# A change to a kernel

A Trainium2 kernel in Tile for eight cores. Each change is traced through the code before it is run; then its result is given, and at the end why.

## The inputs

From the reference program:

~~~python
D_MODEL = 2048
BATCH = 1
SEQ = 256
DEPTH = 2
CONV_CH = 512
CONV_K = 31
SC_CH = 512
SC_K = 3
N_HEADS = 12
HEAD_DIM = 64
ATT_W = N_HEADS * HEAD_DIM
DIL_GROUPS = ((128, 1), (512, 4), (2048, 16))
HEADS_PER_GROUP = N_HEADS // len(DIL_GROUPS)
ATT_OUT = HEADS_PER_GROUP * HEAD_DIM
Q_BLOCK = 64
N_BRANCH = 3
D_FF = -(-8 * D_MODEL // (3 * 256)) * 256
N_IN = 2 * CONV_CH + 3 * SC_CH + 3 * ATT_W + N_BRANCH * D_MODEL
NORM_EPS = 1e-6
LN_EPS = 1e-5
NEG = -1e30
kernel_name = "hybrid_gated_conformer_shortconv_dilated_alibi_encoder"
_drawn_inputs = setup_float32
def setup_float32(seed: int = 0) -> dict:
    key = jax.random.key(0)
    ks = jax.random.split(key, 20)
    def nrm(k, shape, fan_in):
        return jax.random.normal(k, shape, jnp.float32) * (fan_in ** -0.5)
    def gain(k, shape):
        return 1.0 + 0.02 * jax.random.normal(k, shape, jnp.float32)
    def small(k, shape):
        return 0.02 * jax.random.normal(k, shape, jnp.float32)
    return {
        "x": jax.random.normal(ks[0], (BATCH, SEQ, D_MODEL), jnp.float32),
        "norm1_g": gain(ks[1], (DEPTH, D_MODEL)),
        "w_in": nrm(ks[2], (DEPTH, D_MODEL, N_IN), D_MODEL),
        "b_gate": small(ks[3], (DEPTH, N_BRANCH * D_MODEL)),
        "conv_a_w": nrm(ks[4], (DEPTH, CONV_K, CONV_CH), CONV_K),
        "conv_a_b": small(ks[5], (DEPTH, CONV_CH)),
        "ln_a_g": gain(ks[6], (DEPTH, CONV_CH)),
        "ln_a_b": small(ks[7], (DEPTH, CONV_CH)),
        "w_a_out": nrm(ks[8], (DEPTH, CONV_CH, D_MODEL), CONV_CH),
        "conv_b_w": nrm(ks[9], (DEPTH, SC_K, SC_CH), SC_K),
        "w_b_out": nrm(ks[10], (DEPTH, SC_CH, D_MODEL), SC_CH),
        "w_c_out": nrm(ks[11], (DEPTH, ATT_OUT, D_MODEL), ATT_OUT),
        "w_o": nrm(ks[12], (DEPTH, D_MODEL, D_MODEL), D_MODEL),
        "norm2_g": gain(ks[13], (DEPTH, D_MODEL)),
        "w_ffn_gate": nrm(ks[14], (DEPTH, D_MODEL, D_FF), D_MODEL),
        "w_ffn_up": nrm(ks[15], (DEPTH, D_MODEL, D_FF), D_MODEL),
        "w_ffn_down": nrm(ks[16], (DEPTH, D_FF, D_MODEL), D_FF),
        "final_g": gain(ks[17], (D_MODEL,)),
    }
def setup_float32(seed=0):
    import zlib
    import numpy as np
    out = dict(_drawn_inputs(seed))
    spreads = {}
    factors = {'b_gate': 8.0,
     'conv_a_b': 3.246,
     'ln_a_g': 5.185,
     'ln_a_b': 6.511,
     'norm2_g': 3.019,
     'final_g': 2.826}
    for name, (base, spread) in spreads.items():
        noise = np.random.default_rng([zlib.crc32(name.encode()), seed]).standard_normal(out[name].shape)
        drawn = base * np.exp(spread * noise) if base else spread * noise
        out[name] = __import__('jax').numpy.asarray(drawn.astype(out[name].dtype))
    for name, factor in factors.items():
        out[name] = (out[name] * factor).astype(out[name].dtype)
    return out
def setup_inputs():
    return {k: jnp.asarray(v).astype(jnp.bfloat16) for k, v in setup_float32(0).items()}
~~~

## The kernel

This version passes the check below. Parts that the changes do not touch are left out, as marked.

~~~python
import numpy as np
import concourse.bass as bass
from concourse import mybir
BF = mybir.dt.bfloat16
F32 = mybir.dt.float32
AF = mybir.ActivationFunctionType
OP = mybir.AluOpType
AX = mybir.AxisListType
G8 = [list(range(8))]
D, S, DFF = 2048, 256, 5632
NH, HD = 12, 64
NEG = -1e30
INFLIGHT = 3
def input_shard_spec():
    return {}
def _tables():
    slopes = (2.0 ** (-8.0 * np.arange(1, NH + 1) / NH)).astype(np.float32)
    bias = np.full((8, 128, 512), NEG, np.float32)
    blk = np.zeros((8, 128, 2), np.float32)
    sel = np.zeros((8, 128, 256), np.float32)
    msk = np.zeros((8, 128, 1), np.float32)
    i = np.arange(128)
    for r in range(8):
        j, par = r // 2, r % 2
        tq = 2 * i + par
        for col, g, kp in ((0, 0, par), (1, 0, 1 - par), (2, 1, par), (3, 2, par)):
            tk = 2 * i + kp
            dist = np.abs(tq[:, None] - tk[None, :])
            dil = (1, 4, 16)[g]
            ok = (dist % dil == 0) & (dist // dil <= 64)
            b = np.where(ok, -slopes[g * 4 + j] * dist.astype(np.float32), np.float32(NEG))
            bias[r, :, col * 128 : col * 128 + 128] = b
        blk[r, :64, par] = 1.0
        blk[r, 64:, 1 - par] = 1.0
        top = 0 if par == 0 else 1
        sel[r, :, top * 128 : top * 128 + 64] = 1.0
        sel[r, :, (1 - top) * 128 + 64 : (1 - top) * 128 + 128] = 1.0
        msk[r, :64, 0] = 1.0 if par == 0 else 0.0
        msk[r, 64:, 0] = 0.0 if par == 0 else 1.0
    const = np.concatenate([blk, sel, msk, bias], axis=2)
    return const.astype(np.float32)
PACE = {0: {'EE1': 1, 'EE2': 2, 'st': 1, 'br1': 1, 'br2': 2, 'br0': 2, 'm0': 0, 'm1': 1, 'm2': 0, 'x': (1, 1, 1, 7), 'sx': 0,
            'f0': 2, 'f1': 2, 'f2': 1, 'f3': 0, 'f4': 0, 'f5': 3, 'd0': 1, 'd1': 3, 'sd': 1},
        1: {'EE1': 2, 'EE2': 2, 'st': 2, 'br1': 1, 'br2': 1, 'br0': 1, 'm0': 0, 'm1': 1, 'm2': 0, 'x': (1, 1, 1, 7), 'sx': 0,
            'f0': 5, 'f1': 0, 'f2': 0, 'f3': 0, 'f4': 0, 'f5': 0}}
def kernel(tc, ins, outs):
    nc = tc.nc
    out = outs[0]
    V, A, P, T = nc.vector, nc.scalar, nc.gpsimd, nc.tensor
    pid = nc.partition_id()
    par = pid % 2
    j = pid // 2
    q4 = pid // 4
    ctab = nc.inline_tensor(_tables(), name="ctab")
    itab = nc.inline_tensor(np.eye(128, dtype=np.float32), name="itab")
    import contextlib
    es = contextlib.ExitStack()
    cst = es.enter_context(tc.sbuf_pool(name="cst", bufs=1))
    wp = es.enter_context(tc.sbuf_pool(name="wp", bufs=1))
    sb = es.enter_context(tc.sbuf_pool(name="sb", bufs=1))
    rot = es.enter_context(tc.sbuf_pool(name="rot", bufs=2))
    ps = es.enter_context(tc.psum_pool(name="ps", bufs=1))
    es.enter_context(tc.manual_schedule(engines={mybir.EngineType.PE, mybir.EngineType.SP, mybir.EngineType.DVE, mybir.EngineType.Activation, mybir.EngineType.Pool}))
    def mmps(name="mm"):
        return ps.tile([128, 512], F32, name=name, tag="mm", bufs=5)
    def aux(name="aux", dt=F32, w=512):
        return ps.tile([128, w], dt, name=name, tag="aux", bufs=3)
    loads, smalls, LQ = [], [], []
    def wload(o, i, gate=None):
        ins_ = nc.sync.dma_start(out=o, in_=i)
        dep = mybir.DependencyInfo(mybir.DependencyClass.Sync, mybir.DependencyReason.DATA)
        if gate is not None:
            tc.add_manual_dep(ins_.ins, gate.ins.name, dep, reason="pace")
        if len(loads) >= INFLIGHT + 5:
            tc.add_manual_dep(ins_.ins, loads[-INFLIGHT].ins.name, dep, reason="pace")
        loads.append(ins_)
        for _ in range(min(3, len(smalls))):
            o_, i_ = smalls.pop(0)
            nc.sync.dma_start(out=o_, in_=i_)
    def pump(n, gate=None):
        for i in range(n):
            LQ.pop(0)(gate if i == 0 else None)
    def small(o, i):
        smalls.append((o, i))
    warm = cst.tile([128, 1], F32, name="warm")
    V.memset(warm[:], 0.0)
    identf = cst.tile([128, 128], F32, name="identf")
    A.dma_start(out=identf[:], in_=itab[:, :])
    prmA_ = cst.tile([34, 144], BF, name="prmA")
    prmA = prmA_[:, 0:128]
    A.dma_start(out=prmA[0:16, :], in_=ins["norm1_g"][0].rearrange("(k p) -> k p", p=128))
    A.activation(warm[:], warm[:], AF.Tanh)
    warmw = sb.tile([128, 256], BF, name="warmw", tag="fT0")
    V.memset(warmw[:], 0.0)
    warmp = mmps("warmp")
    for i in range(15):
        T.matmul(warmp[:, 0:256], lhsT=warmw[:, 0:128], rhs=warmw[:], start=True, stop=True)
    prmB_ = cst.tile([74, 144], BF, name="prmB")
    prmB = prmB_[:, 0:128]
    choff = par * 256 + j * 64
    def dup(row0, n, src):
        nc.sync.dma_start(prmB[row0 : row0 + n, :].rearrange("r (o c) -> r o c", o=2),
              src.rearrange("r (o c) -> r o c", o=1).to_broadcast([n, 2, 64]))
    ct = cst.tile([128, 259], F32, name="ct")
    blk = ct[:, 0:2]
    selE, selO = ct[:, 2:130], ct[:, 130:258]
    mskp = ct[:, 258:259]
    small(prmA[16:18, :], ins["norm1_g"][1].rearrange("(k p) -> k p", p=128)[bass.ds(pid * 2, 2), :])
    for l in range(2):
        small(prmA[18 + 2 * l : 20 + 2 * l, :], ins["norm2_g"][l].rearrange("(k p) -> k p", p=128)[bass.ds(pid * 2, 2), :])
    for l in range(2):
        for b in range(3):
            r0 = 22 + 6 * l + 2 * b
            small(prmA[r0 : r0 + 2, :], ins["b_gate"][l].rearrange("(k p) -> k p", p=128)[bass.ds(pid * 2 + 16 * b, 2), :])
    xt = [sb.tile([128, D], BF, name=f"xt{p_}", tag=f"mT{p_}") for p_ in range(2)]
    xv = ins["x"][0].rearrange("(t two) d -> two t d", two=2)
    xo_t = sb.tile([128, 2, 256], BF, name="xo_t", tag="xs")
    for p_ in range(2):
        A.dma_start(out=xo_t[:, p_, :], in_=xv[p_][:, bass.ds(pid * 256, 256)])
    fgb = cst.tile([128, 256], BF, name="fgb")
    small(fgb[:], ins["final_g"][bass.ds(pid * 256, 256)].rearrange("(o n) -> o n", o=1).to_broadcast([128, 256]))
    abias_t = cst.tile([128, 512], F32, name="abias_t")
    small(abias_t[:], ctab[bass.ds(pid, 1), :, 259:771].rearrange("o p f -> p (o f)"))
    abias = abias_t[:]
    def load_x(c0, c1):
        for p_ in range(2):
            wload(xt[p_][:, c0:c1], xv[p_][:, c0:c1])
    def wview(w):
        return w.rearrange("(r h p) n -> h p r n", h=2, p=128)
    u_off = [pid * 256 + q4 * 1536, 3584 + pid * 256 - q4 * 3072, 1024 + pid * 128 + q4 * 3072]
    u_w = [256, 256, 128]
    own = bass.ds(pid * 256, 256)
    WU = {}
    def load_u(l, u, s_, gate=None):
        t = wp.tile([128, 8, u_w[u]], BF, name=f"wu{u}{s_}", tag=f"wu{u}{s_}")
        kv = ins["w_in"][l].rearrange("(k p) n -> p k n", p=128)
        ksl = slice(8 * s_, 8 * s_ + 8) if l == 0 else slice(s_, 16, 2)
        wload(t[:], kv[:, ksl, bass.ds(u_off[u], u_w[u])], gate)
        WU[(u, s_)] = t
    WG, WB, WO, WF, WD = {}, {}, {}, {}, {}
    def queue(o_fn, i):
        LQ.append(lambda gate: wload(o_fn(), i, gate))
    def load_g(l, b):
        wi = wview(ins["w_in"][l])
        for h in range(2):
            def mk(h=h):
                WG[(b, h)] = wp.tile([128, 8, 256], BF, name=f"wg{b}{h}", tag=f"wg{b}{h}")
                return WG[(b, h)][:]
            queue(mk, wi[h][:, :, bass.ds(4864 + b * 2048 + pid * 256, 256)])
    def load_br(l, put):
        for nm, key in (("w_b_out", "b"), ("w_c_out", "c"), ("w_a_out", "a")):
            t = wp.tile([128, 4, 256], BF, name=f"w{key}", tag=f"w{key}")
            for R in range(8):
                row = 64 * (R // 2) + (256 * (R % 2) if key != "c" else 0)
                put(t[16 * R : 16 * R + 16, :, :], ins[nm][l][row : row + 64, own].rearrange("(c t) n -> c t n", t=4))
            WB[key] = t
    def load_o(l):
        wo = wview(ins["w_o"][l])
        for h in range(2):
            def mk(h=h):
                WO[h] = wp.tile([128, 8, 256], BF, name=f"wo{h}", tag=f"wo{h}")
                return WO[h][:]
            queue(mk, wo[h][:, :, own])
    def load_up(l):
        gv, uv = wview(ins["w_ffn_gate"][l]), wview(ins["w_ffn_up"][l])
        for h in range(2):
            def mk(h=h):
                WF[(0, h)] = wp.tile([128, 2, 8, 256], BF, name=f"wf{h}", tag=f"wf{h}")
                return WF[(0, h)][:, 0]
            queue(mk, gv[h][:, :, bass.ds(pid * 704, 256)])
            queue(lambda h=h: WF[(0, h)][:, 1], uv[h][:, :, bass.ds(pid * 704, 256)])
        for h in range(2):
            for r in (0, 4):
                def mk(h=h, r=r):
                    if r == 0:
                        WF[(1, h)] = wp.tile([128, 8, 896], BF, name=f"wr{h}", tag=f"wr{h}")
                    return WF[(1, h)][:, r : r + 4, 0:448]
                queue(mk, gv[h][:, r : r + 4, bass.ds(pid * 704 + 256, 448)])
                queue(lambda h=h, r=r: WF[(1, h)][:, r : r + 4, 512:896], uv[h][:, r : r + 4, bass.ds(pid * 704 + 256, 384)])
        for h in range(2):
            queue(lambda h=h: WF[(1, h)][:, :, 448:512], uv[h][:, :, bass.ds(pid * 704 + 640, 64)])
    def load_d(l):
        dv = ins["w_ffn_down"][l].rearrange("(r k) n -> k r n", r=8)
        for i in range(5):
            def mk(i=i):
                WD[i] = wp.tile([128, 8, 256], BF, name=f"wd{i}", tag=("wg20", "wg21", "wg10", "wg11", "wg00")[i])
                return WD[i][:]
            queue(mk, dv[128 * i : 128 * i + 128][:, :, own])
    def load_d5(l):
        t5 = wp.tile([128, 4, 256], BF, name="wd5", tag="wd5")
        for R in range(8):
            A.dma_start(out=t5[16 * R : 16 * R + 16, :, :], in_=ins["w_ffn_down"][l][704 * R + 640 : 704 * R + 704, own].rearrange("(c t) n -> c t n", t=4))
        WD[5] = t5
    def load_w(l, order):
        for b in order:
            load_g(l, b)
        load_o(l)
        load_up(l)
        load_d(l)
    hold, smalls = smalls, []
# ... lines 201 to 203 left out
    load_u(0, 1, 0)
    dup(0, 62, ins["conv_a_w"].rearrange("l k c -> (l k) c")[:, bass.ds(choff, 64)])
    dup(62, 6, ins["conv_b_w"].rearrange("l k c -> (l k) c")[:, bass.ds(choff, 64)])
    for q_, nm in enumerate(("conv_a_b", "ln_a_g", "ln_a_b")):
        dup(68 + 2 * q_, 2, ins[nm][:, bass.ds(choff, 64)])
    nc.sync.dma_start(ct[:], ctab[bass.ds(pid, 1), :, 0:259].rearrange("o p f -> p (o f)"))
    load_u(0, 0, 1)
    smalls.extend(hold)
    load_u(0, 1, 1)
    load_u(0, 2, 0)
# ... lines 214 to 217 left out
    ident = cst.tile([128, 128], BF, name="ident")
    V.tensor_copy(ident[:], identf[:])
    onesf = cst.tile([128, 128], F32, name="onesf")
    V.memset(onesf[:], 1.0)
    mhalf = cst.tile([128, 2], F32, name="mhalf")
    V.memset(mhalf[:], -0.5)
    Apad = [cst.tile([128, 144], BF, name=f"Apad{i}") for i in range(2)]
    Bpad = [cst.tile([128, 144], BF, name=f"Bpad{i}") for i in range(2)]
    for t in Apad + Bpad:
        V.memset(t[:], 0.0)
    snd_o = cst.tile([64, 2, 128], BF, name="snd_o")
    V.memset(snd_o[:], 0.0)
    pa0 = aux("pa0", BF, 512)
    T.transpose(pa0[:, 0:16], prmA[0:16, :], ident[0:16, 0:16])
    g10 = cst.tile([128, 16], F32, name="g10")
    V.tensor_copy(g10[:], pa0[:, 0:16])
    xT = [sb.tile([128, 8, 256], BF, name=f"xT{h}", tag=f"xTa{h}") for h in range(2)]
    def prep(kts):
        for kt in kts:
            tp = aux("tp", BF, 512)
            for p_ in range(2):
                T.transpose(tp[:, p_ * 128 : p_ * 128 + 128], xt[p_][:, kt * 128 : kt * 128 + 128], ident[:])
            if kt % 2:
                A.activation(xT[kt % 2][:, kt // 2, :], tp[:, 0:256], AF.Copy, scale=g10[:, kt : kt + 1])
            else:
                V.tensor_scalar(xT[kt % 2][:, kt // 2, :], tp[:, 0:256], g10[:, kt : kt + 1], None, OP.mult)
    xown = sb.tile([128, 2, 256], F32, name="xown")
    pA = cst.tile([128, 34], F32, name="pA")
    pB = cst.tile([128, 74], F32, name="pB")
    bgh = cst.tile([128, 12], F32, name="bgh")
    g2h = cst.tile([128, 4], F32, name="g2h")
    def params_b():
        pb = aux("pb", BF, 512)
        T.transpose(pb[:, 0:74], prmB, ident[0:74, 0:74])
        V.tensor_copy(pB[:], pb[:, 0:74])
    def params_a():
        pa = aux("pa", BF, 1024)
        T.transpose(pa[:, 512:546], prmA[0:34, :], ident[0:34, 0:34])
        for mt in range(2):
            for p_ in range(2):
                T.transpose(pa[:, mt * 256 + p_ * 128 : mt * 256 + p_ * 128 + 128], xo_t[:, p_, mt * 128 : mt * 128 + 128], ident[:])
        def copy_out():
            V.tensor_copy(pA[:], pa[:, 512:546])
            V.tensor_scalar(bgh[:], pA[:, 22:34], 0.5, None, OP.mult)
            V.tensor_scalar(g2h[:], pA[:, 18:22], 0.5, None, OP.mult)
            A.activation(xown[:].rearrange("p a b -> p (a b)"), pa[:, 0:512], AF.Copy)
        return copy_out
    def layer_params(l):
        Vp = rot.tile([128, 18], F32, name="Vp")
# ... lines 267 to 269 left out
        cf = rot.tile([128, 36], F32, name="cf")
        dlt = rot.tile([128, 17], F32, name="dlt")
# ... lines 272 to 277 left out
        vb = rot.tile([128, 4], F32, name="vb")
        V.memset(vb[:], 0.0)
        V.tensor_copy(vb[:, 1:3], Wb[:, 0:3:2])
        db = rot.tile([128, 3], F32, name="db")
        V.tensor_tensor(db[:], vb[:, 1:4], vb[:, 0:3], OP.subtract)
        V.scalar_tensor_tensor(cf[:, 33:36], db[:], mskp, vb[:, 0:3], OP.mult, OP.add)
        dg = cst.tile([128, 36, 128], BF, name=f"diag{l}", tag="diag", bufs=1)
        def diags(idx, eng=V):
            for i in idx:
                if eng is A:
                    A.activation(dg[:, i, :], ident[:], AF.Copy, scale=cf[:, i : i + 1])
                else:
                    V.tensor_scalar(dg[:, i, :], ident[:], cf[:, i : i + 1], None, OP.mult)
        lnh = cst.tile([128, 2], F32, name=f"lnh{l}")
        V.tensor_scalar(lnh[:, 0:1], pB[:, 70 + l : 71 + l], 0.5, None, OP.mult)
        V.tensor_scalar(lnh[:, 1:2], pB[:, 72 + l : 73 + l], 0.5, None, OP.mult)
        return dg, lnh, pB[:, 68 + l : 69 + l], diags
    def rstd_bcast(tot, nm):
        return rstd_mm(rstd_pow(tot, nm), nm)
    def rstd_pow(tot, nm):
        ms = rot.tile([128, 2], F32, name="ms" + nm)
        V.tensor_scalar(ms[:], tot, 1.0 / D, 1e-6, OP.mult, OP.add)
        rs = rot.tile([128, 2], F32, name="rs" + nm)
        P.tensor_tensor(rs[:], ms[:], mhalf[:], OP.pow)
        return rs
    def rstd_diag(rs):
        dgm = rot.tile([128, 2, 128], F32, name="dgm")
        for p_ in range(2):
            V.tensor_scalar(dgm[:, p_, :], identf[:], rs[:, p_ : p_ + 1], None, OP.mult)
        return dgm
    def rstd_mm(rs, nm):
        dgm = rs if nm == "1d" else rstd_diag(rs)
        nm = nm[0]
        bp = aux("bp")
        T.matmul(bp[:, 0:256], lhsT=onesf[:], rhs=dgm[:].rearrange("p a b -> p (a b)"), start=True, stop=True)
        rb = sb.tile([128, 256], F32, name="rb" + nm, tag="rb")
        V.tensor_copy(rb[:], bp[:, 0:256])
        rh = sb.tile([128, 256], F32, name="rh" + nm, tag="rh")
        A.activation(rh[:], bp[:, 0:256], AF.Copy, scale=0.5)
        return rb, rh
    class Exch:
        def __init__(self, stream, outs_, n):
            self.cm = tc.collective(replica_groups=G8, shared_outs=outs_, sems=n, stream=stream)
            self.cc = self.cm.__enter__()
            self.free = list(self.cc.sems)
        def send(self, dst, src, pat="R p f -> S p R f", **kw):
            sem = self.free.pop(0)
            inc = self.cc.remote_dma_broadcast_einops(dst, src, remote_sem=sem, repeat=pat, **kw)
            self.cc.wait_inc(sem, inc, acquire=[dst])
        def send2(self, dst, pieces):
            sem, inc = self.free.pop(0), 0
            for d, s_ in pieces:
                inc += self.cc.remote_dma_broadcast_einops(d, s_, remote_sem=sem, rearrange="R p S f -> S p R f")
            self.cc.wait_inc(sem, inc, acquire=[dst])
        def close(self):
            self.cm.__exit__(None, None, None)
    class SendX:
        def __init__(self, gcols, gscaled, c, psums, mms, pace, buf, ex=None):
            self.nm = "1" if buf == "a" else "2"
            self.sq = sb.tile([128, 2, 256], F32, name="sq", tag="sq")
            xg = sb.tile([128, 2, 256], F32, name="xg")
            xs = sb.tile([128, 2, 256], BF, name="xs", tag="xs")
# ... lines 340 to 342 left out
            def own_update(mt):
                V.scalar_tensor_tensor(xown[:, mt, :], psums[mt], c, xown[:, mt, :], OP.mult, OP.add)
                A.activation(self.sq[:, mt, :], xown[:, mt, :], AF.Square)
# ... lines 346 to 356 left out
        def stats(self, l):
            sst = sb.tile([128, 2], F32, name="sst")
            sp_ = aux("sp")
            for p_ in range(2):
                for mt in range(2):
                    T.matmul(sp_[:, p_ : p_ + 1], lhsT=self.sq[:, mt, p_ * 128 : p_ * 128 + 128], rhs=onesf[:, 0:1], start=mt == 0, stop=mt == 1)
            gt = V.tensor_copy(sst[:], sp_[:, 0:2])
            self.ex.send(self.sall[:], sst[:])
            pump(PACE[0]["sd"] if self.nm == "1" else PACE[l]["sx"], gt)
        def bcast(self, nm):
            tot = rot.tile([128, 2], F32, name="tot")
            V.tensor_reduce(tot[:], self.sall[:].rearrange("p r f -> p f r"), AX.X, OP.add)
            return rstd_bcast(tot[:], nm)
# ... lines 370 to 372 left out
    for l in range(2):
        if l == 0:
            rz = [sb.tile([128, 8, 128], BF, name=f"rz{u}") for u in range(3)]
            sall0 = sb.tile([128, 8, 2], F32, name="sall0")
            stall = sb.tile([128, 8, 4], F32, name="stall")
            zex = Exch("z", [t[:] for t in rz] + [sall0[:], stall[:]], 5)
        zps = {}
        tiles = [(0, 0), (0, 1), (1, 0), (1, 1), (2, 0)]
        for ut in tiles:
            zps[ut] = mmps("zps")
        def zmm(ut, s_, idx=range(8)):
            u, t = ut
            for i in idx:
                kt = 8 * s_ + i if l == 0 else 2 * i + s_
                T.matmul(zps[ut][:, 0:256], lhsT=WU[(u, s_)][:, i, t * 128 : t * 128 + 128], rhs=xT[kt % 2][:, kt // 2, :],
                         start=(s_ == 0 and i == 0), stop=(s_ == 1 and i == 7))
        if l == 0:
            ss0 = sb.tile([128, 2], F32, name="ss0")
            prep(range(0, 8))
            for p_ in range(2):
                jk = rot.tile([128, 256], BF, name="jk", tag="b512", bufs=5)
# ... lines 394 to 403 left out
            ssq0 = rot.tile([128, 2], F32, name="ssq0")
# ... lines 405 to 421 left out
        else:
# ... lines 423 to 427 left out
            zmm(tiles[1], 1)
            rb1, rh1 = sx.bcast("1")
            for ut in tiles[2:]:
                zmm(ut, 1)
        def dyn(t, pr, idx):
            return t[pr, bass.ds(idx, 1), :].rearrange("p o f -> p (o f)")
        lo, hi, al = slice(0, 64), slice(64, 128), slice(0, 128)
        tgt = sb.tile([128, 6, 256], BF, name="tgt", tag="fT4")
        gps = {}
        def gate(b, mt, part=None, cs=slice(0, 256), gp=None):
            if part != 1:
                gps[(b, mt)] = gp or mmps("gp")
            gp = gps[(b, mt)]
            for h in range(2):
                if part is None or part == h:
                    for r in range(8):
                        T.matmul(gp[:, cs], lhsT=WG[(b, h)][:, r, mt * 128 : mt * 128 + 128], rhs=xT[h][:, r, cs],
                                 start=(h == 0 and r == 0), stop=(h == 1 and r == 7))
        def gate_out(b, mt, cs=slice(0, 256)):
            zh = rot.tile([128, 256], F32, name="zh", tag="f1k", bufs=4)
            V.tensor_tensor(zh[:, cs], gps[(b, mt)][:, cs], rh1[:, cs], OP.mult)
            A.activation(tgt[:, mt * 3 + b, cs], zh[:, cs], AF.Tanh, bias=bgh[:, 6 * l + 2 * b + mt : 6 * l + 2 * b + mt + 1])
        for u in range(3):
            EE = sb.tile([64, 2, 4, 256], BF, name=f"EE{u}", tag=f"mT{u % 2}")
            E1, E2 = EE[:, 0], EE[:, 1]
            for t in range(2 if u < 2 else 1):
                for b2 in range(2):
                    pr = slice(64 * b2, 64 * b2 + 64)
                    V.tensor_tensor(E1[:, 2 * t + b2, :], zps[(u, t)][pr, 0:256], rb1[pr, :], OP.mult)
            if u == 2:
                A.activation(E1[:, 2:4, :], E1[:, 0:2, :], AF.Copy)
            for p_ in range(2):
                src = E1[:, :, 128 - 128 * p_ : 256 - 128 * p_]
                if p_:
                    gt = V.tensor_copy(E2[:, :, 128:256], src)
                else:
                    A.activation(E2[:, :, 0:128], src, AF.Copy)
            zex.send2(rz[u][:], [(rz[u][0:64], E1.rearrange("p j (q f) -> p (j q) f", q=2)), (rz[u][64:128], E2.rearrange("p j (q f) -> p (j q) f", q=2))])
            if u == 0 and l == 0:
                pa_out()
            if u:
                pump(PACE[l][f"EE{u}"], gt)
            if u == 1:
                tg = rot.tile([128, 128], BF, name="tg")
                A.activation(tg[:], dyn(rz[0], al, 2 + par), AF.Tanh, scale=0.5)
                V.scalar_tensor_tensor(Apad[0][:, 8:136], tg[:], 1.0, dyn(rz[0], al, par), OP.add, OP.mult)
                V.tensor_copy(Apad[1][lo, 8:136], Apad[0][hi, 8:136])
                V.tensor_copy(Apad[1][hi, 8:136], Apad[0][lo, 8:136])
                kx = rot.tile([64, 128], BF, name="kx")
                V.tensor_copy(kx[:], rz[0][hi, 7, :])
        def conv_a():
            cps = aux("cps")
            for i in range(32):
                src, s = (Apad[0], i - 7) if i < 15 else (Apad[1], i - 15 - 8)
                T.matmul(cps[:, 0:128], lhsT=dg[:, i, :], rhs=src[:, 8 + s : 136 + s], start=i == 0, stop=i == 31)
            return cps
        gate(1, 0)
        cps = conv_a()
        gate_out(1, 0)
        scp = aux("scp")
        T.matmul(scp[:, 0:128], lhsT=rz[0][lo, 4, :], rhs=rz[0][lo, 7, :], start=True, stop=True)
        T.matmul(scp[:, 128:256], lhsT=rz[0][lo, 4, :], rhs=kx[:], start=True, stop=True)
        T.matmul(scp[:, 256:384], lhsT=rz[0][lo, 5, :], rhs=rz[1][lo, 0, :], start=True, stop=True)
        T.matmul(scp[:, 384:512], lhsT=rz[0][lo, 6, :], rhs=rz[1][lo, 1, :], start=True, stop=True)
        C = rot.tile([128, 128], F32, name="C", tag="f512", bufs=5)
        A.activation(C[:], cps[:, 0:128], AF.Identity, bias=cab)
        C2 = rot.tile([128, 128], F32, name="C2", tag="f512", bufs=5)
# ... lines 495 to 498 left out
        ss = rot.tile([128, 512], F32, name="ss", tag="f2k", bufs=2)
        V.scalar_tensor_tensor(ss[:], scp[:], 0.125, abias, OP.mult, OP.add)
        nmx = rot.tile([128, 1], F32, name="nmx")
        V.tensor_reduce(nmx[:], ss[:], AX.X, OP.max, negate=True)
        pp = rot.tile([128, 512], BF, name="pp", tag="b1k", bufs=3)
        sm = rot.tile([128, 1], F32, name="sm")
        A.activation(pp[:], ss[:], AF.Exp, bias=nmx[:], accum_out=sm[:])
        gate(1, 1, 0)
        stp = aux("stp")
        T.matmul(stp[:, 0:2], lhsT=C[:], rhs=blk, start=True, stop=True)
        T.matmul(stp[:, 2:4], lhsT=C2[:], rhs=blk, start=True, stop=True)
        st = sb.tile([128, 4], F32, name="st")
        gt = V.tensor_copy(st[:], stp[:, 0:4])
        pump(PACE[l]["st"], gt)
        zex.send(stall[:], st[:])
        zex.close()
        rx = [sb.tile([128, 4, 256], BF, name=f"rx{i}", tag=f"fT{i+1}") for i in range(3)]
        mT = [sb.tile([128, 8, 256], BF, name=f"mT{h}", tag=f"mT{h}") for h in range(2)]
        xTb = [sb.tile([128, 8, 256], BF, name=f"xT{h}", tag=f"xTb{h}") for h in range(2)]
        sallb = sb.tile([128, 8, 2], F32, name="sallb")
        mex = Exch("m", [t[:] for t in rx + mT + xTb] + [sallb[:]], 12)
        ri = rot.tile([128, 1], F32, name="ri")
        V.reciprocal(ri[:], sm[:])
        pn = rot.tile([128, 512], BF, name="pn", tag="b1k", bufs=3)
        V.tensor_scalar(pn[:], pp[:], ri[:], None, OP.mult)
        gate(1, 1, 1)
        bps = aux("bps")
        T.matmul(bps[:, 0:128], lhsT=dg[:, 32, :], rhs=Bpad[0][:, 8:136], start=True, stop=False)
        for i in range(3):
            T.matmul(bps[:, 0:128], lhsT=dg[:, 33 + i, :], rhs=Bpad[1][:, 7 + i : 135 + i], start=False, stop=i == 2)
        v2 = rot.tile([64, 128], BF, name="v2")
        V.tensor_copy(v2[:], dyn(rz[2], lo, 4 + q4))
        snd_b = sb.tile([64, 2, 128], BF, name="snd_b")
        V.tensor_tensor(snd_b[:, bass.ds(par, 1), :].rearrange("p o f -> p (o f)"), bps[lo, 0:128], dyn(rz[2], lo, 2 * par + q4), OP.mult)
        gt = V.tensor_tensor(snd_b[:, bass.ds(1 - par, 1), :].rearrange("p o f -> p (o f)"), bps[hi, 0:128], dyn(rz[2], hi, 2 * par + q4), OP.mult)
        def send_br(i, s_, gt):
            pump(PACE[l][f"br{i}"], gt)
            mex.send(rx[i][:], s_[:].rearrange("p a b -> p (a b)"), "R (c t) f -> S (R c) t f", sizes={"c": 16})
        send_br(1, snd_b, gt)
        gate_out(1, 1)
        gate(2, 0, 0)
        vps = aux("vps", BF, 512)
        T.transpose(vps[:, 0:128], rz[1][:, 2, :], ident[:])
        T.transpose(vps[:, 128:192], rz[1][lo, 3, :], ident[lo, 0:64])
        T.transpose(vps[:, 192:256], v2[:], ident[lo, 0:64])
        vv = rot.tile([128, 4, 64], BF, name="vv")
        A.activation(vv[:].rearrange("p a b -> p (a b)"), vps[:, 0:256], AF.Copy)
        ptp = aux("ptp", BF, 512)
        for b in range(4):
            T.transpose(ptp[:, b * 128 : b * 128 + 128], pn[:, b * 128 : b * 128 + 128], ident[:])
        pt = rot.tile([128, 512], BF, name="pt", tag="b1k", bufs=3)
        A.activation(pt[:], ptp[:], AF.Copy)
        gate(2, 0, 1)
        gate(2, 1, 0)
        tot4 = rot.tile([128, 4], F32, name="tot4")
        V.tensor_reduce(tot4[:], stall[:].rearrange("p r f -> p f r"), AX.X, OP.add)
        vals = rot.tile([128, 4], F32, name="vals")
        V.tensor_scalar(vals[:, 0:4:2], tot4[:, 0:2], 1.0 / 512, None, OP.mult)
        m2 = rot.tile([128, 2], F32, name="m2")
        V.tensor_tensor(m2[:], vals[:, 0:4:2], vals[:, 0:4:2], OP.mult)
        va = rot.tile([128, 2], F32, name="va")
        V.scalar_tensor_tensor(va[:], tot4[:, 2:4], 1.0 / 512, m2[:], OP.mult, OP.subtract)
        V.tensor_scalar(va[:], va[:], 0.0, 1e-5, OP.max, OP.add)
        P.tensor_tensor(vals[:, 1:4:2], va[:], mhalf[:], OP.pow)
        ops_ = aux("ops_")
        for b in range(4):
            T.matmul(ops_[0:64, 0:128], lhsT=vv[:, b, :], rhs=pt[:, b * 128 : b * 128 + 128], start=b == 0, stop=b == 3)
        gt = V.tensor_copy(snd_o[:, bass.ds(par, 1), :].rearrange("p o f -> p (o f)"), ops_[0:64, 0:128])
        send_br(2, snd_o, gt)
        dl = rot.tile([128, 4, 128], F32, name="dl", tag="f2k", bufs=2)
        for i in range(4):
            if i % 2:
                A.activation(dl[:, i, :], identf[:], AF.Copy, scale=vals[:, i : i + 1])
            else:
                V.tensor_scalar(dl[:, i, :], identf[:], vals[:, i : i + 1], None, OP.mult)
        gate_out(2, 0)
        gate(2, 1, 1)
        bcp = aux("bcp")
        T.matmul(bcp[:, 0:256], lhsT=selE, rhs=dl[:, 0:2, :].rearrange("p a b -> p (a b)"), start=True, stop=False)
        T.matmul(bcp[:, 0:256], lhsT=selO, rhs=dl[:, 2:4, :].rearrange("p a b -> p (a b)"), start=False, stop=True)
        uu = rot.tile([128, 128], F32, name="uu", tag="f512", bufs=5)
        V.tensor_tensor(uu[:], C[:], bcp[:, 0:128], OP.subtract)
        V.tensor_tensor(uu[:], uu[:], bcp[:, 128:256], OP.mult)
        hh = rot.tile([128, 128], F32, name="hh", tag="f512", bufs=5)
        V.tensor_scalar(hh[:], uu[:], lnh[:, 0:1], lnh[:, 1:2], OP.mult, OP.add)
        th = rot.tile([128, 128], F32, name="th", tag="f512", bufs=5)
        A.activation(th[:], hh[:], AF.Tanh)
        snd_a = sb.tile([64, 2, 128], BF, name="snd_a")
        V.scalar_tensor_tensor(snd_a[:, bass.ds(par, 1), :].rearrange("p o f -> p (o f)"), th[lo], 1.0, hh[lo], OP.add, OP.mult)
        gt = V.scalar_tensor_tensor(snd_a[:, bass.ds(1 - par, 1), :].rearrange("p o f -> p (o f)"), th[hi], 1.0, hh[hi], OP.add, OP.mult)
        send_br(0, snd_a, gt)
        gate_out(2, 1)
        gate(0, 0)
        gate_out(0, 0)
        halves = [slice(0, 128), slice(128, 256)]
        mbc = []
        for mt in range(2):
            mm = []
            for i, key in ((1, "b"), (2, "c")):
                yp = mmps("yp") if i == 1 else aux("yp")
                for t in range(4):
                    T.matmul(yp[:, 0:256], lhsT=WB[key][:, t, mt * 128 : mt * 128 + 128], rhs=rx[i][:, t, :], start=t == 0, stop=t == 3)
                m_ = rot.tile([128, 256], F32, name=f"m{i}", tag="f1k", bufs=4)
                V.scalar_tensor_tensor(m_[:], tgt[:, mt * 3 + i, :], 1.0, yp[:, 0:256], OP.add, OP.mult)
                mm.append(m_)
            V.tensor_tensor(mm[0][:], mm[0][:], mm[1][:], OP.add)
            mbc.append(mm[0])
        for mt in range(2):
            for n_, cs in enumerate(halves):
                if mt:
                    gp = mmps("gp")
                    gate(0, 1, None, cs, gp)
                    gate_out(0, 1, cs)
                ya = aux("ya")
                for t in range(4):
                    T.matmul(ya[:, 0:128], lhsT=WB["a"][:, t, mt * 128 : mt * 128 + 128], rhs=rx[0][:, t, cs], start=t == 0, stop=t == 3)
                m_ = rot.tile([128, 128], F32, name="ma", tag="f512", bufs=5)
                V.scalar_tensor_tensor(m_[:], tgt[:, mt * 3, cs], 1.0, ya[:, 0:128], OP.add, OP.mult)
                msd = rot.tile([128, 128], BF, name="msd", tag="b512", bufs=5)
                gt = V.tensor_tensor(msd[:], m_[:], mbc[mt][:, cs], OP.add)
                mex.send(mT[mt][:, :, cs], msd[:])
                if mt or n_:
                    pump(PACE[l][f"m{mt + mt * n_}"], gt)
        wps = [mmps("wps")[:, 0:256] for mt in range(2)]
        def womm(mt, h, cs):
            for r in range(8):
                T.matmul(wps[mt][:, cs], lhsT=WO[h][:, r, mt * 128 : mt * 128 + 128], rhs=mT[h][:, r, cs],
                         start=(h == 0 and r == 0), stop=(h == 1 and r == 7))
        def wo_piece(mt, cs):
            if mt == 0:
                womm(0, 0, cs)
                womm(1, 0, cs)
            womm(mt, 1, cs)
        def pace_x(n_, gt):
            pump(PACE[l]["x"][n_], gt)
        sx = SendX(pA[:, 18 + 2 * l : 20 + 2 * l], g2h[:, 2 * l : 2 * l + 2], 0.5, wps, wo_piece, pace_x, "b", (mex, xTb, sallb))
        xT = sx.xT
        load_d5(l)
        acts = []
        def act_loads(n):
            for _ in range(min(n, len(acts))):
                o_, i_ = acts.pop(0)
                A.dma_start(out=o_, in_=i_)
# ... lines 642 to 646 left out
        fT = [sb.tile([128, 8, 256], BF, name=f"fT{i}", tag=f"fT{i}") for i in range(5)] + [sb.tile([128, 4, 256], BF, name="fT5")]
        with_stats = sx
        def mmcol(pt_, i, up, h, cs=slice(0, 256)):
            for r in range(8):
                if i < 2:
                    w = WF[(0, h)][:, up, r, 128 * i : 128 * i + 128]
                else:
                    c0 = 128 * (i - 2) + (512 if up else 0)
                    w = WF[(1, h)][:, r, c0 : c0 + 128]
                T.matmul(pt_[:, cs], lhsT=w, rhs=xT[h][:, r, cs], start=(h == 0 and r == 0), stop=(h == 1 and r == 7))
# ... lines 657 to 659 left out
        for p_, (i, up) in ft_:
# ... lines 661 to 663 left out
        for p_, (i, up) in ft_:
            mmcol(p_, i, up, 1, halves[0])
        for p_, (i, up) in ft_:
            mmcol(p_, i, up, 0, halves[1])
        for p_, (i, up) in ft_[:3]:
            mmcol(p_, i, up, 1, halves[1])
        rb2, rh2 = sx.bcast("2")
        with tc.collective(replica_groups=G8, shared_outs=[t[:] for t in fT], sems=6, stream="f") as cc:
            def finish(i, gp, up):
# ... lines 673 to 675 left out
                gh = rot.tile([128, 256], F32, name="gh", tag="f1k", bufs=4)
                V.tensor_tensor(gh[0:n], gp[0:n, 0:256], rh2[0:n], OP.mult)
                t_ = rot.tile([128, 256], BF, name="ft", tag="b512", bufs=5)
                A.activation(t_[0:n], gh[0:n], AF.Tanh)
                us = rot.tile([128, 256], BF, name="us", tag="b512", bufs=5)
                V.tensor_tensor(us[0:n], usrc, rbu, OP.mult)
                a_ = rot.tile([128, 256], BF, name="fa", tag="b512", bufs=5)
                V.scalar_tensor_tensor(a_[0:n], t_[0:n], 1.0, gh[0:n], OP.add, OP.mult)
                fs = sb.tile([128, 256], BF, name="fs", tag="fs", bufs=3)
# ... lines 685 to 688 left out
                else:
                    inc = cc.remote_dma_broadcast_einops(fT[i][:], fs[0:64], remote_sem=cc.sems[i], repeat="R (c t) f -> S (R c) t f", sizes={"c": 16})
                cc.wait_inc(cc.sems[i], inc, acquire=[fT[i][:]])
            finish(0, first[0], first[1])
            if l == 0:
# ... lines 694 to 710 left out
        ks = [(i, r) for i in range(5) for r in range(8)] + [(5, t) for t in range(4)]
        if l == 0:
            dps = [mmps("dps")[:, 0:256] for _ in range(2)]
            def dpart(mt, n0, n1):
                for n_ in range(n0, n1):
                    i, r = ks[n_]
                    T.matmul(dps[mt], lhsT=WD[i][:, r, mt * 128 : mt * 128 + 128], rhs=fT[i][:, r, :], start=n_ == 0, stop=n_ == 43)
            def dmm(mt, cs):
                if mt == 0:
                    dpart(0, 0, 16)
                    dpart(1, 0, 16)
                dpart(mt, 16, 44)
            def pace_d(mt, gt):
                if mt:
                    load_w(1, (1, 2, 0))
                    pump(PACE[0]["d1"], gt)
                else:
                    pump(PACE[0]["d0"], gt)
            rz = [sb.tile([128, 8, 128], BF, name=f"rz{u}") for u in range(3)]
            xTa = [sb.tile([128, 8, 256], BF, name=f"xT{h}", tag=f"xTa{h}") for h in range(2)]
            salla = sb.tile([128, 8, 2], F32, name="salla")
            stall = sb.tile([128, 8, 4], F32, name="stall")
            zex = Exch("z", [t[:] for t in rz + xTa] + [salla[:], stall[:]], 7)
            sx = SendX(pA[:, 16:18], pA[:, 16:18], 1.0, dps, dmm, pace_d, "a", (zex, xTa, salla))
            xT = sx.xT
            act_loads(10)
            smalls.extend(acts)
    xtok = sb.tile([128, 2, 256], F32, name="xtok", tag="sq")
    for p_ in range(2):
        tp = aux("tpf")
        for mt in range(2):
            T.transpose(tp[:, mt * 128 : mt * 128 + 128], xown[:, mt, p_ * 128 : p_ * 128 + 128], identf[:])
        A.activation(xtok[:, p_, :], tp[:, 0:256], AF.Copy)
    fin = [sb.tile([128, 8, 256], BF, name=f"fin{p_}", tag=f"xTa{p_}") for p_ in range(2)]
    fst = [sb.tile([128, 2, 8], F32, name=f"fst{p_}") for p_ in range(2)]
    ov = out[0].rearrange("(t two) d -> two t d", two=2)
    fex = Exch("x", [fin[0][:], fin[1][:], fst[0][:], fst[1][:]], 8)
    def finish_rows(p_):
        tt_ = rot.tile([128, 1], F32, name="tt_")
        V.tensor_reduce(tt_[:], fst[p_][:].rearrange("p a b -> p (a b)"), AX.X, OP.add)
        V.tensor_scalar(tt_[:], tt_[:], 1.0 / D, 1e-6, OP.mult, OP.add)
        rr = rot.tile([128, 1], F32, name="rr")
        P.tensor_tensor(rr[:], tt_[:], mhalf[:, 0:1], OP.pow)
        ob = sb.tile([128, 8, 256], BF, name=f"ob{p_}", tag=f"mT{p_}")
        for hs in halves if p_ else [slice(0, 256)]:
            V.tensor_scalar(ob[:, :, hs], fin[p_][:, :, hs], rr[:], None, OP.mult)
        nc.sync.dma_start(out=ov[p_], in_=ob[:].rearrange("p r f -> p (r f)"))
    for p_ in range(2):
        for c_, cs in enumerate(halves):
            dp = mmps("dpf")
            for n_, (i, r) in enumerate(ks):
                T.matmul(dp[:, 0:128], lhsT=fT[i][:, r, p_ * 128 : p_ * 128 + 128], rhs=WD[i][:, r, cs], start=n_ == 0, stop=n_ == 43)
            if p_ and c_ == 0:
                finish_rows(0)
            xf = rot.tile([128, 128], F32, name="xf", tag="f512", bufs=5)
            V.tensor_tensor(xf[:], dp[:, 0:128], xtok[:, p_, cs], OP.add)
            s1 = rot.tile([128, 1], F32, name="s1")
            jk = rot.tile([128, 128], BF, name="jk", tag="b512", bufs=5)
            A.activation(jk[:], xf[:], AF.Square, accum_out=s1[:])
            fex.send(fst[p_][:, c_, :], s1[:], "R p f -> S p (R f)")
            fx = rot.tile([128, 128], BF, name="fx", tag="b512", bufs=5)
            V.tensor_tensor(fx[:], xf[:], fgb[:, cs], OP.mult)
            fex.send(fin[p_][:, :, cs], fx[:])
    finish_rows(1)
    fex.close()
    assert not LQ and not smalls, (len(LQ), len(smalls))
    es.close()
~~~

## The check

Each version is built for the chip and then run in the instruction-level simulator with its race detector on. The run must end, and the outputs must be finite and agree with the reference within bounds. A version can fail by a data race, a semaphore race, a deadlock, NaN or inf, wrong values, a read of memory that it has not written, or a refusal by the build. The simulator fills memory that was never written with NaN and refuses most reads of bytes that still belong to an earlier tile. Tile gives a tile its slot at its first write; tiles of one tag take their slots in the order in which the code first writes them, while other ready work may be reordered; a deadlock over slots is found when the kernel is built. The race detector takes semaphore waits and drains, with what follows from them, as order. Queue order serves between TensorE's matmuls and transposes, except in the row-tile case below; on another engine it does not order a compute instruction's write after an earlier compute instruction's read, whatever the distance. It also counts as data races, when nothing orders them, two engines on one PSUM bank and 32-partition quadrant, reads included; two matmuls from different row tiles of one tiling mode into one bank and quadrant; and two Pool instructions in which different Q7 cores both read or both write the same 16 partitions, the cores being counted from each operand's start partition. A wait on an engine's compute instruction covers its earlier compute instructions. Most reads of SBUF or PSUM bytes last written under another tensor's name are refused, padding included.

## Change 1, to the kernel above

~~~diff
--- before.py
+++ after.py
@@ -21,7 +21,7 @@
     msk = np.zeros((8, 128, 1), np.float32)
     i = np.arange(128)
     for r in range(8):
-        j, par = r // 2, r % 2
+        j, par = r % 4, r // 4
         tq = 2 * i + par
         for col, g, kp in ((0, 0, par), (1, 0, 1 - par), (2, 1, par), (3, 2, par)):
             tk = 2 * i + kp
@@ -48,9 +48,8 @@
     out = outs[0]
     V, A, P, T = nc.vector, nc.scalar, nc.gpsimd, nc.tensor
     pid = nc.partition_id()
-    par = pid % 2
-    j = pid // 2
-    q4 = pid // 4
+    par = pid // 4
+    j2 = (pid % 4) // 2
     ctab = nc.inline_tensor(_tables(), name="ctab")
     itab = nc.inline_tensor(np.eye(128, dtype=np.float32), name="itab")
     import contextlib
@@ -97,7 +96,7 @@
         T.matmul(warmp[:, 0:256], lhsT=warmw[:, 0:128], rhs=warmw[:], start=True, stop=True)
     prmB_ = cst.tile([74, 144], BF, name="prmB")
     prmB = prmB_[:, 0:128]
-    choff = par * 256 + j * 64
+    choff = pid * 64
     def dup(row0, n, src):
         nc.sync.dma_start(prmB[row0 : row0 + n, :].rearrange("r (o c) -> r o c", o=2),
               src.rearrange("r (o c) -> r o c", o=1).to_broadcast([n, 2, 64]))
@@ -127,7 +126,7 @@
             wload(xt[p_][:, c0:c1], xv[p_][:, c0:c1])
     def wview(w):
         return w.rearrange("(r h p) n -> h p r n", h=2, p=128)
-    u_off = [pid * 256 + q4 * 1536, 3584 + pid * 256 - q4 * 3072, 1024 + pid * 128 + q4 * 3072]
+    u_off = [pid * 256 + par * 1536, 3584 + pid * 256 - par * 3072, 1024 + pid * 128 + par * 3072]
     u_w = [256, 256, 128]
     own = bass.ds(pid * 256, 256)
     WU = {}
@@ -150,9 +149,12 @@
     def load_br(l, put):
         for nm, key in (("w_b_out", "b"), ("w_c_out", "c"), ("w_a_out", "a")):
             t = wp.tile([128, 4, 256], BF, name=f"w{key}", tag=f"w{key}")
-            for R in range(8):
-                row = 64 * (R // 2) + (256 * (R % 2) if key != "c" else 0)
-                put(t[16 * R : 16 * R + 16, :, :], ins[nm][l][row : row + 64, own].rearrange("(c t) n -> c t n", t=4))
+            src = ins[nm][l][:, own].rearrange("(p t) n -> p t n", t=4)
+            if key == "c":
+                put(t[0:64], src)
+                put(t[64:128], src)
+            else:
+                put(t[:], src)
             WB[key] = t
     def load_o(l):
         wo = wview(ins["w_o"][l])
@@ -225,8 +227,6 @@
     Bpad = [cst.tile([128, 144], BF, name=f"Bpad{i}") for i in range(2)]
     for t in Apad + Bpad:
         V.memset(t[:], 0.0)
-    snd_o = cst.tile([64, 2, 128], BF, name="snd_o")
-    V.memset(snd_o[:], 0.0)
     pa0 = aux("pa0", BF, 512)
     T.transpose(pa0[:, 0:16], prmA[0:16, :], ident[0:16, 0:16])
     g10 = cst.tile([128, 16], F32, name="g10")
@@ -448,21 +448,21 @@
             V.tensor_tensor(zh[:, cs], gps[(b, mt)][:, cs], rh1[:, cs], OP.mult)
             A.activation(tgt[:, mt * 3 + b, cs], zh[:, cs], AF.Tanh, bias=bgh[:, 6 * l + 2 * b + mt : 6 * l + 2 * b + mt + 1])
         for u in range(3):
-            EE = sb.tile([64, 2, 4, 256], BF, name=f"EE{u}", tag=f"mT{u % 2}")
+            EE = sb.tile([64, 2, 2, 4, 128], BF, name=f"EE{u}", tag=f"mT{u % 2}")
             E1, E2 = EE[:, 0], EE[:, 1]
             for t in range(2 if u < 2 else 1):
                 for b2 in range(2):
                     pr = slice(64 * b2, 64 * b2 + 64)
-                    V.tensor_tensor(E1[:, 2 * t + b2, :], zps[(u, t)][pr, 0:256], rb1[pr, :], OP.mult)
+                    V.tensor_tensor(E1[:, :, 2 * t + b2, :], zps[(u, t)][pr, 0:256].rearrange("p (q f) -> p q f", q=2), rb1[pr, :].rearrange("p (q f) -> p q f", q=2), OP.mult)
             if u == 2:
-                A.activation(E1[:, 2:4, :], E1[:, 0:2, :], AF.Copy)
+                A.activation(E1[:, :, 2:4, :], E1[:, :, 0:2, :], AF.Copy)
             for p_ in range(2):
-                src = E1[:, :, 128 - 128 * p_ : 256 - 128 * p_]
+                src = E1[:, 1 - p_]
                 if p_:
-                    gt = V.tensor_copy(E2[:, :, 128:256], src)
+                    gt = V.tensor_copy(E2[:, 1], src)
                 else:
-                    A.activation(E2[:, :, 0:128], src, AF.Copy)
-            zex.send2(rz[u][:], [(rz[u][0:64], E1.rearrange("p j (q f) -> p (j q) f", q=2)), (rz[u][64:128], E2.rearrange("p j (q f) -> p (j q) f", q=2))])
+                    A.activation(E2[:, 0], src, AF.Copy)
+            zex.send2(rz[u][:], [(rz[u][0:64], E1.rearrange("p q j f -> p (q j) f")), (rz[u][64:128], E2.rearrange("p q j f -> p (q j) f"))])
             if u == 0 and l == 0:
                 pa_out()
             if u:
@@ -527,13 +527,14 @@
         for i in range(3):
             T.matmul(bps[:, 0:128], lhsT=dg[:, 33 + i, :], rhs=Bpad[1][:, 7 + i : 135 + i], start=False, stop=i == 2)
         v2 = rot.tile([64, 128], BF, name="v2")
-        V.tensor_copy(v2[:], dyn(rz[2], lo, 4 + q4))
+        V.tensor_copy(v2[:], dyn(rz[2], lo, 4 + j2))
         snd_b = sb.tile([64, 2, 128], BF, name="snd_b")
-        V.tensor_tensor(snd_b[:, bass.ds(par, 1), :].rearrange("p o f -> p (o f)"), bps[lo, 0:128], dyn(rz[2], lo, 2 * par + q4), OP.mult)
-        gt = V.tensor_tensor(snd_b[:, bass.ds(1 - par, 1), :].rearrange("p o f -> p (o f)"), bps[hi, 0:128], dyn(rz[2], hi, 2 * par + q4), OP.mult)
+        V.tensor_tensor(snd_b[:, bass.ds(par, 1), :].rearrange("p o f -> p (o f)"), bps[lo, 0:128], dyn(rz[2], lo, 2 * par + j2), OP.mult)
+        gt = V.tensor_tensor(snd_b[:, bass.ds(1 - par, 1), :].rearrange("p o f -> p (o f)"), bps[hi, 0:128], dyn(rz[2], hi, 2 * par + j2), OP.mult)
         def send_br(i, s_, gt):
             pump(PACE[l][f"br{i}"], gt)
-            mex.send(rx[i][:], s_[:].rearrange("p a b -> p (a b)"), "R (c t) f -> S (R c) t f", sizes={"c": 16})
+            dst = rx[i][:, :, 0:128] if i == 2 else rx[i][:]
+            mex.send(dst, s_ if i == 2 else s_[:].rearrange("p a b -> p (a b)"), "R (c t) f -> S (R c) t f", sizes={"c": 16})
         send_br(1, snd_b, gt)
         gate_out(1, 1)
         gate(2, 0, 0)
@@ -563,8 +564,9 @@
         ops_ = aux("ops_")
         for b in range(4):
             T.matmul(ops_[0:64, 0:128], lhsT=vv[:, b, :], rhs=pt[:, b * 128 : b * 128 + 128], start=b == 0, stop=b == 3)
-        gt = V.tensor_copy(snd_o[:, bass.ds(par, 1), :].rearrange("p o f -> p (o f)"), ops_[0:64, 0:128])
-        send_br(2, snd_o, gt)
+        snd_o = rot.tile([64, 128], BF, name="snd_o")
+        gt = V.tensor_copy(snd_o[:], ops_[0:64, 0:128])
+        send_br(2, snd_o[:], gt)
         dl = rot.tile([128, 4, 128], F32, name="dl", tag="f2k", bufs=2)
         for i in range(4):
             if i % 2:
@@ -596,8 +598,14 @@
             mm = []
             for i, key in ((1, "b"), (2, "c")):
                 yp = mmps("yp") if i == 1 else aux("yp")
-                for t in range(4):
-                    T.matmul(yp[:, 0:256], lhsT=WB[key][:, t, mt * 128 : mt * 128 + 128], rhs=rx[i][:, t, :], start=t == 0, stop=t == 3)
+                if i == 1:
+                    for t in range(4):
+                        T.matmul(yp[:, 0:256], lhsT=WB[key][:, t, mt * 128 : mt * 128 + 128], rhs=rx[i][:, t, :], start=t == 0, stop=t == 3)
+                else:
+                    for p_, cs in enumerate(halves):
+                        pr = slice(64 * p_, 64 * p_ + 64)
+                        for t in range(4):
+                            T.matmul(yp[:, cs], lhsT=WB[key][pr, t, mt * 128 : mt * 128 + 128], rhs=rx[i][pr, t, 0:128], start=t == 0, stop=t == 3)
                 m_ = rot.tile([128, 256], F32, name=f"m{i}", tag="f1k", bufs=4)
                 V.scalar_tensor_tensor(m_[:], tgt[:, mt * 3 + i, :], 1.0, yp[:, 0:256], OP.add, OP.mult)
                 mm.append(m_)
@@ -733,8 +741,7 @@
             zex = Exch("z", [t[:] for t in rz + xTa] + [salla[:], stall[:]], 7)
             sx = SendX(pA[:, 16:18], pA[:, 16:18], 1.0, dps, dmm, pace_d, "a", (zex, xTa, salla))
             xT = sx.xT
-            act_loads(10)
-            smalls.extend(acts)
+            act_loads(4)
     xtok = sb.tile([128, 2, 256], F32, name="xtok", tag="sq")
     for p_ in range(2):
         tp = aux("tpf")
@@ -755,11 +762,18 @@
         for hs in halves if p_ else [slice(0, 256)]:
             V.tensor_scalar(ob[:, :, hs], fin[p_][:, :, hs], rr[:], None, OP.mult)
         nc.sync.dma_start(out=ov[p_], in_=ob[:].rearrange("p r f -> p (r f)"))
+    dpf = {(p_, c_): mmps("dpf") for p_ in range(2) for c_ in range(2)}
+    def dfin(p_, c_, n0, n1):
+        for n_ in range(n0, n1):
+            i, r = ks[n_]
+            T.matmul(dpf[(p_, c_)][:, 0:128], lhsT=fT[i][:, r, p_ * 128 : p_ * 128 + 128], rhs=WD[i][:, r, halves[c_]], start=n_ == 0, stop=n_ == 43)
+    for p_ in range(2):
+        for c_ in range(2):
+            dfin(p_, c_, 0, 16)
     for p_ in range(2):
         for c_, cs in enumerate(halves):
-            dp = mmps("dpf")
-            for n_, (i, r) in enumerate(ks):
-                T.matmul(dp[:, 0:128], lhsT=fT[i][:, r, p_ * 128 : p_ * 128 + 128], rhs=WD[i][:, r, cs], start=n_ == 0, stop=n_ == 43)
+            dp = dpf[(p_, c_)]
+            dfin(p_, c_, 16, 44)
             if p_ and c_ == 0:
                 finish_rows(0)
             xf = rot.tile([128, 128], F32, name="xf", tag="f512", bufs=5)
~~~

### Trace

1. The hunks, in order.
- `_tables`: `j, par = r % 4, r // 4`; contents of `ctab` per core.
- Kernel head: `par = pid // 4`, new `j2`, `j` and `q4` removed.
- `choff = pid * 64`: source columns of `prmB`.
- `u_off`: `q4` replaced by `par`.
- `load_br`: 24 DMAs a layer become 4; `wc` gets the same 64-partition source twice.
- The constant `snd_o` and its memset are removed.
- `EE` becomes `[64, 2, 2, 4, 128]`, tags `mT0`/`mT1`, with new write and send views.
- `v2`, `snd_b`: `q4` replaced by `j2`. `send_br(2)` sends into `rx[2][:, :, 0:128]`.
- `snd_o` becomes a `rot` tile `[64, 128]`.
- Branch c: two groups of four K=64 matmuls into `yp = aux("yp")`.
- `act_loads(4)`, and `smalls.extend(acts)` is removed.
- Tail: four `dpf` tiles of tag `mm`, 16 matmuls each first, then 28.

2. Core mapping. Old core `2j + par` becomes core `4·par + j`.
- Old `choff = par*256 + j*64`; new `pid*64 = (4·par + j)*64`, the same value. Core 5 has par 1, j 1, and 320 both ways.
- `u_off` used `pid // 4`, which is now `par`. The weight columns per sender are unchanged: core 3, u=1, gives 3584+768 = 4352; core 7, u=2, gives 1024+896+3072 = 4992, ending at 5120, under N_IN = 11008.
- Old `q4 = pid // 4 = j // 2` for the receiver; new `j2 = (pid % 4) // 2 = j // 2`. Indices `4 + j2` ≤ 5 and `2*par + j2` ≤ 3 lie inside the 8 senders.
- Uses of `j` or `q4` in omitted lines, among them the `Bpad` fill, cannot be seen.

3. `EE`. The size is 2·2·4·128·2 B = 4096 B a partition, as before. `E1[:, :, 2t+b2, :]` is `[64, 2, 128]`, and both inputs are viewed `p q f`. There is one PSUM input and one SBUF input.
- For u<2, j = 0..3 are all written. For u=2, j = 0,1 come from VectorE and j = 2,3 from the ScalarE copy.
- `E2[:, 0] = E1[:, 1]` and `E2[:, 1] = E1[:, 0]` write all of E2.
- The send order `(q j)` gives destination S = 4q + j, which matches step 2. Nothing unwritten is sent.

4. `load_br`. For a and b, partition p with index t holds row 4p+t. `rx` from sender R puts channel 4c+t on partition 16R+c. With channels `64R + 4c + t = 4(16R+c) + t`, these agree.
- For c, `w_c_out` has 256 rows, so `src` is `[64, 4, 256]`. Senders 0–3 (par 0) fill partitions 0–63 with row 64j+4c+t, and senders 4–7 (par 1) fill 64–127 with the same rows. The duplicate load fits.

5. `snd_o` and `rx[2]`. `V.tensor_copy(snd_o[:], ops_[0:64, 0:128])` writes the whole tile before the send, so the removed memset is not needed. Only columns 0:128 of `rx[2]` are written, and the new matmuls read `rx[i][pr, t, 0:128]` only. The acquire is on that same `dst`. The stale half is never read in the printed lines.

6. DMA counts. The lines that fill `acts` are left out. If `load_br(1, …)` is their only source, the old 24 = 10 + 14 becomes 4, which `act_loads(4)` drains. The `pump` counts draw on `LQ`, which this change does not touch.

7. Branch c matmuls, run by hand for mt=0, i=2. `yp = aux("yp")` is `[128, 512]` F32, 2 KiB, one bank.
- p_=0: `pr` = 0:64, `cs` = 0:128. Four matmuls, lhsT `wc[0:64, t, 0:128]`, rhs `rx[2][0:64, t, 0:128]`, output `yp[:, 0:128]` on all 128 partitions.
- p_=1: `pr` = 64:128, `cs` = 128:256. Four matmuls, operands starting at partition 64, output `yp[:, 128:256]`, on the same bank and all four quadrants.
- The Trainium skill, "TensorE: Matmul & The Clock Gate", states that the row tile comes from the operands' start partition, and that matmuls in distinct row groups run concurrently. The first group is row tile 0 and the second is row tile 64, both with K=64 and M=128, so one tiling mode.

8. Do the written-bits spoil the sum? The second `start=True` clears the bank's bits, but the first group has had its `stop` at t=3 and nothing accumulates into columns 0:128 afterwards. The data stays, so the values would be right if the groups were ordered.

9. Is anything between the last matmul of p_=0 and the first of p_=1?
- They are adjacent on TensorE, with no drain, no manual dependency and no other engine's instruction in the loop.
- The outputs are disjoint columns, so there is no write-after-write on bytes.
- The inputs of p_=1 (`rx[2]`, second `wc` DMA) give waits on DMA semaphores only, and these do not follow from the first group's completion.
- Tile gives two TensorE instructions in one bank queue order only. The check does not accept queue order across row tiles, and it counts two matmuls from different row tiles of one mode into one bank and quadrant as a data race.
- The Trainium skill, "PSUM — Partial Sum Buffer", says different row tiles may not use one bank at once, that software must synchronise them, and that this was measured as a collision error.
- The passing code avoided this: in `scp` every operand starts at partition 0, with `kx` copied down from `hi`.

The pair is unordered in layer 0, mt=0, on every core and every schedule, and again for mt=1 and in layer 1.

10. Tail. Four `dpf` tiles are live under tag `mm` with `bufs=5`, each in its own bank, so interleaved groups do not clear each other's bits. `start` is at n_=0 and `stop` at 43, and 0..15 plus 16..43 covers all 44. Earlier `mm` tiles are released by the FFN `finish` reads, which do not depend on any `dpf` matmul in the printed lines. No slot cycle shows. Each VectorE read of `dp` follows that tile's last matmul while TensorE writes another bank.

11. Space. PSUM stays 5 + 3 banks. SBUF loses 512 B in `cst` and gains 2·256 B in `rot`, which is no growth.

12. Weighing. The index remapping is consistent in steps 2–5. A build refusal is possible only through omitted lines or the new send views, and nothing printed shows one. The row-tile conflict in `yp` follows from printed lines and needs no unlucky timing. The forecast is a data race on the PSUM bank of `yp` in layer 0.

Verdict before the run: it fails with a data race (chance of passing: 6 in 100).

### Result

The version failed with a data race.

~~~text
concourse.bass_interp.WorkerRaceCondition: Worker process crashed during simulation: 3 (exit code 1), 4 (exit code 1), 5 (exit code 1), 6 (exit code 1), 7 (exit code 1), 8 (exit code 1)
Worker 3 raised bass_rust.PsumBankConflict: PSUM bank conflict (core 2): PE WRITE(yp_772) and the earlier PE WRITE(yp_772) both use PSUM bank 7, partitions 0-31, and nothing orders them: the earlier instruction is PE instruction #551 and engine PE is only synchronized with PE instructions through #485. PSUM collision: two Tensor Engine matmuls from different row tiles (stationary operands at SBUF partitions 0 and 64, tiling mode 64x128) write the same PSUM bank quadrant (partitions 0-127 and 0-127) without ordering. The PE array runs different row tiles of one tiling mode concurrently; on trn2 [cut]
Prior Instruction I-776 :  PE Matmult out=[dt.float32@yp_772_set:[[512, 128], [1, 128]]] in=[dt.bfloat16@rx2_608_set+768:[[1024, 64], [1, 128]], dt.bfloat16@wc_184_set+768:[[1024, 64], [1, 128]]] start_tensor_calc=False stop_tensor_calc=True tile_size=(64, 128) tile_position=(0, 0) ldweights=False  layer=timed_kernel
Current Instruction I-777 :  PE Matmult out=[dt.float32@yp_772_set+128:[[512, 128], [1, 128]]] in=[dt.bfloat16@rx2_608_set+65536:[[1024, 64], [1, 128]], dt.bfloat16@wc_184_set+65536:[[1024, 64], [1, 128]]] start_tensor_calc=True stop_tensor_calc=False tile_size=(64, 128) tile_position=(64, 0) ldweights=False  layer=timed_kernel
Prior Instruction Traceback:
File "kernel.py", line 608, in kernel
T.matmul(yp[:, cs], lhsT=WB[key][pr, t, mt * 128 : mt * 128 + 128], rhs=rx[i][pr, t, 0:128], start=t == 0, stop=t == 3)
~~~

## Trying a fix

Step 9 of the trace found this fault. I-776, row tile (0, 0), ends the first group in `yp_772`; I-777, row tile (64, 0), starts the second in bank 7. Nothing orders #551: PE is synchronized only through #485. Each row tile needs its own PSUM tile.

~~~diff
--- before.py
+++ after.py
@@ -598,15 +598,20 @@
             mm = []
             for i, key in ((1, "b"), (2, "c")):
-                yp = mmps("yp") if i == 1 else aux("yp")
+                yps = []
                 if i == 1:
+                    yp = mmps("yp")
+                    yps.append((yp, slice(0, 256)))
                     for t in range(4):
                         T.matmul(yp[:, 0:256], lhsT=WB[key][:, t, mt * 128 : mt * 128 + 128], rhs=rx[i][:, t, :], start=t == 0, stop=t == 3)
                 else:
                     for p_, cs in enumerate(halves):
+                        yp = aux("yp")
+                        yps.append((yp, cs))
                         pr = slice(64 * p_, 64 * p_ + 64)
                         for t in range(4):
-                            T.matmul(yp[:, cs], lhsT=WB[key][pr, t, mt * 128 : mt * 128 + 128], rhs=rx[i][pr, t, 0:128], start=t == 0, stop=t == 3)
+                            T.matmul(yp[:, 0:128], lhsT=WB[key][pr, t, mt * 128 : mt * 128 + 128], rhs=rx[i][pr, t, 0:128], start=t == 0, stop=t == 3)
                 m_ = rot.tile([128, 256], F32, name=f"m{i}", tag="f1k", bufs=4)
-                V.scalar_tensor_tensor(m_[:], tgt[:, mt * 3 + i, :], 1.0, yp[:, 0:256], OP.add, OP.mult)
+                for yp, cs in yps:
+                    V.scalar_tensor_tensor(m_[:, cs], tgt[:, mt * 3 + i, cs], 1.0, yp[:, 0 : cs.stop - cs.start], OP.add, OP.mult)
                 mm.append(m_)
             V.tensor_tensor(mm[0][:], mm[0][:], mm[1][:], OP.add)
~~~

The two row tiles now write different live `aux` tiles, hence different banks, in both `mt` passes and both layers. Two of three `aux` slots are needed at once; reuse waits for the VectorE read, which follows the matmuls. PSUM stays at 5 + 3 banks, and the two reads fill all 256 columns of `m_`. A deadlock looks unlikely. The remaining risk is a fault later in the kernel that the early stop hid, in left-out lines or the new tail. Chance of passing: 82 in 100.

The patched version passed the check.

The pass confirms that separate `aux` tiles cure the fault: row tiles 0 and 64 may still overlap, now in different banks. Nothing of the change is given up; each branch-c product takes two VectorE reads and two `aux` slots. "Each row tile needs its own PSUM tile" is too strong, since a wait between the groups would also order them. The patched version was not run on a chip. No other printed place shows the slip.

## Why change 1 failed

The rule that decides the case comes from the Trainium skill, "PSUM — Partial Sum Buffer": two row tiles may not write one bank and quadrant at once. Before the change this matmul used all 128 partitions in a single group, so there was one row tile. A chip would likely be harmed too (not run): that page reports error 1004 for this pairing at four or more fp32 columns per matmul, and these write 128.

The trace in hindsight. Steps 7 and 9 decided it, and both hold. Step 6 rested on the left-out lines that fill `acts`, step 2 on unseen uses of `j` and `q4`, and step 10 on the partly printed `finish`. The pass of the patched version shows that the new send views, the index remapping, the four DMAs and the four live `dpf` tiles hold together under the check. The trace named no second fault, and the run showed none.

To carry over. When two matmuls of one tiling mode run on different row tiles (here operands starting at partitions 0 and 64), check whether their outputs share a PSUM bank and quadrant and, if they do, whether a wait orders the two; disjoint columns and TensorE queue order do not separate different row tiles.
